# A change to a kernel

A Trainium2 kernel in raw Bass. Each change is traced through the code before it is run; then its result is given, and at the end why.

## The inputs

From the reference program:

~~~python
D_MODEL = 1024
BATCH = 1
SEQ = 256
DEPTH = 2
DEC_BATCH = 8
DEC_SEQ = 1
PAST_LEN = 2048
PAGE_SIZE = 128
HEAD_SIZE = 64
N_HEADS = D_MODEL // HEAD_SIZE
DECAY_LORA = 64
AAA_LORA = 64
GATE_LORA = 128
CONV_WIDTH = 31
D_FF = ((8 * D_MODEL // 3 + 127) // 128) * 128
N_EXPERTS = 8
TOP_K = 2
D_FF_EXPERT = D_FF // 2
N_RWKV = (DEPTH + 1) // 2
N_CONV = DEPTH // 2
RMS_EPS = 1e-6
LN_EPS = 1e-5
GN_EPS = 64e-5
kernel_name = "rwkv7_conformer_conv_hybrid_adaln_step"
~~~

The reference program's inputs, by name, type and shape:

~~~text
x_prompt: float32 [1, 256, 1024]
x_sample: float32 [8, 1, 1024]
state_wkv: float32 [1, 8, 16, 64, 64]
state_shift: float32 [1, 8, 1024]
state_conv: float32 [1, 8, 30, 1024]
c_prompt: float32 [1, 1024]
c_sample: float32 [8, 1024]
ada_w: float32 [2, 1024, 6144]
ada_b: float32 [2, 6144]
norm_mix_g: float32 [2, 1024]
norm_ffn_g: float32 [2, 1024]
rw_mu: float32 [1, 6, 1024]
rw_wr: float32 [1, 1024, 1024]
rw_wk: float32 [1, 1024, 1024]
rw_wv: float32 [1, 1024, 1024]
rw_wo: float32 [1, 1024, 1024]
rw_w0: float32 [1, 1024]
rw_w1: float32 [1, 1024, 64]
rw_w2: float32 [1, 64, 1024]
rw_a0: float32 [1, 1024]
rw_a1: float32 [1, 1024, 64]
rw_a2: float32 [1, 64, 1024]
rw_g1: float32 [1, 1024, 128]
rw_g2: float32 [1, 128, 1024]
rw_kk: float32 [1, 1024]
rw_ka: float32 [1, 1024]
rw_rk: float32 [1, 16, 64]
rw_lnx_g: float32 [1, 1024]
rw_lnx_b: float32 [1, 1024]
cv_pw1_w: float32 [1, 1024, 2048]
cv_pw1_b: float32 [1, 2048]
cv_dw_w: float32 [1, 31, 1024]
cv_dw_b: float32 [1, 1024]
cv_ln_g: float32 [1, 1024]
cv_ln_b: float32 [1, 1024]
cv_pw2_w: float32 [1, 1024, 1024]
cv_pw2_b: float32 [1, 1024]
ffn_w1: float32 [1, 1024, 2816]
ffn_w3: float32 [1, 1024, 2816]
ffn_w2: float32 [1, 2816, 1024]
moe_router_w: float32 [1, 1024, 8]
moe_router_b: float32 [1, 8]
moe_w1: float32 [1, 8, 1024, 1408]
moe_w3: float32 [1, 8, 1024, 1408]
moe_w2: float32 [1, 8, 1408, 1024]
final_g: float32 [1024]
final_ada_w: float32 [1024, 2048]
final_ada_b: float32 [2048]
~~~

## The kernel

This version passes the check below. Parts that the changes do not touch are left out, as marked.

~~~python
from contextlib import ExitStack
import concourse.bass as bass
from concourse import mybir
F32 = mybir.dt.float32
I32 = mybir.dt.int32
ALU = mybir.AluOpType
ACT = mybir.ActivationFunctionType
AX = mybir.AxisListType.X
D = 1024
NB = D // 128
SEQ = 256
NS = 8
T = SEQ + NS
NC = 1 + NS
C = 64
NCH = SEQ // C
CW = 31
TAPS = 18
NG = 1
NV = 6
NF = 22
NE = 8
FE = 11
CAP = 96
NJ = NE + (2 * T) // CAP
BIG = 4096.0
RMS_EPS, LN_EPS, GN_EPS = 1e-6, 1e-5, 64e-5
DECAY = -0.6065306597126334
# ... lines 29 to 34 left out
NPAR = _n
SLOT = 2048
MSLOT = 3 * D
# ... lines 38 to 45 left out
    for n, key in enumerate(then):
        plan.append((key, FE * 128 if key[0] == "down" else SLOT, order[n % 12]))
    late = [s for s in (order[(len(then) + n) % 12] for n in range(12)) if s < 8]
    plan += [(("pw1", n), SLOT, late[n]) for n in range(8)]
    plan += [(("pw2", n), SLOT, 8 + n) for n in range(4)]
    return plan, first
def build(nc, io):
    ctx = ExitStack()
    with ctx:
        arena = ctx.enter_context(nc.sbuf_tensor("arena", [128, 53100], F32))
        top = [0]
        def at(off, *shape):
            n = 1
            for s in shape:
                n *= s
            v = arena[:, off:off + n]
            if len(shape) == 2:
                v = v.rearrange("p (a b) -> p a b", a=shape[0])
            if len(shape) == 3:
                v = v.rearrange("p (a b c) -> p a b c", a=shape[0], b=shape[1])
            return v
        def keep(*shape):
            n = 1
            for s in shape:
                n *= s
            v = at(top[0], *shape)
            top[0] += n
            return v
# ... lines 74 to 77 left out
        ident = keep(128)
# ... lines 79 to 82 left out
        m_p = keep(128)
        m_pt = keep(128)
        m_32t = keep(128)
        m_64t = keep(128)
        scanm = keep(T)
        scr = keep(NB, T)
        rstd = keep(T)
        rtmp = keep(T)
        gain = keep(NB, NC)
        smt = keep(2, NB, NS)
        eps = keep(4)
        csil = keep(NB, NC)
        tg = keep(T)
        arow = keep(2, 512)
        id64 = keep(C)
        tri = keep(128)
        iota_c = keep(CAP)
        iota_e = keep(NE)
        eidx = keep(16)
        shb = keep(NB, NC)
        shf = keep(NB, NS)
        rwt = keep(NB, NE)
        rbr = keep(NE)
        tset = keep(2)
        base = top[0]
        ring1 = [at(base + SLOT * n, SLOT) for n in range(4)]
# ... lines 109 to 120 left out
        st = [at(ck + C * NB * n, NB, C) for n in range(26)]
        p_, pt_, m32, m64, pp_, ppt, p4_, p4t, tt_, ww_, xst, sast = st[:12]
        uu, nt, qbt, qkt, btm, ktm, vtm = (st[12 + 2 * n:14 + 2 * n] for n in range(7))
        s0st = at(ck + 1024 * 18, NB, C)
        sp0 = ck + 1024 * 19
        smp = at(sp0, 6 * NB, NS)
        sst = [at(sp0 + 384 + 512 * n, NS, C) for n in range(2)]
        sq1, sq2, sq3 = (at(sp0 + 384 + 1024 + 512 * n, NS, C) for n in range(3))
        ecl = at(sp0 + 384 + 2560, NB, NCH)
        assert sp0 + 384 + 2560 + 32 <= 53100
        yy = h[:, :, 1:T + 1]
        bonus = scr
        oo, scr2 = (at(ck + 2112 * n, NB, T) for n in (4, 5))
        gg = at(ck + C * NB * 26, NB, T)
        hsum = at(ck + C * NB * 26 + 2112, NB, 16)
        hrep = at(ck + C * NB * 26 + 2240, NB, 128)
        gsd = at(ck + C * NB * 26 + 3264, T)
        assert C * NB * 26 + 3264 + T <= 1024 * 18
        ring2 = [at(base + SLOT * n, SLOT) for n in range(12)]
# ... lines 140 to 149 left out
        NDG = (NF * T - 2 * T) // 128
# ... lines 151 to 159 left out
        mt0 = mo + 3072 + 1056 + 576 + 264 + 1024
# ... lines 161 to 170 left out
        flg = at(mt0 + 348, 16)
        pos = at(mt0 + 364, 16)
        jm = at(mt0 + 380, 16)
        rx = at(mt0 + 412, 3, 16)
        gx = at(mt0 + 460, 3, 16)
        jt = at(mt0 + 508, 3, 16)
        jobf = at(mt0 + 556, 8)
        mx = at(mt0 + 564, 6)
        silm = at(mt0 + 644, 2, CAP)
        assert mt0 + 644 + 192 <= 53100, mt0 + 964
        jobi = ctx.enter_context(nc.sbuf_tensor("jobi", [1, 8], I32))
        bank = [ctx.enter_context(nc.psum_tensor(f"bank{n}", [128, 512], F32)) for n in range(8)]
        SEMS = """consts masks c_in csil par_in x_in lora_in shift_in conv_in router_in ada_mm ada_row ada_tr ada_ev
            square norm_sum norm_root hmul hadd hsamp hscaled xx xi kk_sq rk_prod p1_ready expc zeros e_P e_PT
            e_M32 e_M64 e_U1 e_NT e_QBT e_QKT e_U2 e_U3 e_T4 e_U4 e_T5 e_U5 e_U6 e_P2 e_P2T e_P4 e_P4T e_P8
            e_Btm e_Ktm e_Vtm e_W e_W2 e_X e_SA e_Y e_S0 s_in s_out s_terms s_read s_fold heads_ready
            gn_square gn_sum gn_root gn_rstd gn_mid gn_out ff_up ff_h x_new glu_gate glu_mm conv_done tap
            tap_g tapped_g diag conv_mm conv_ev ln_mean ln_centered ln_square ln_root ln_scaled z_ready logits
            tokmajor tok_ev ranks_in ranked sel selg gath xe_ev w13 sil hev job y_ev sel_t selt_ev scat
            scat_ev curr curg x_job diff ediff joblist y_out shift_o wkv_o conv_o shb_ready table dve_chain
            pool_chain""".split()
        sems = {name: ctx.enter_context(nc.semaphore(name)) for name in SEMS}
        S = sems.__getitem__
        slot_in = [ctx.enter_context(nc.semaphore(f"slot_in{n}")) for n in range(12)]
        mslot_in = [ctx.enter_context(nc.semaphore(f"mslot_in{n}")) for n in range(FE)]
        cfull = [ctx.enter_context(nc.semaphore(f"chunk_bank_full{n}")) for n in range(4)]
        pfull = [ctx.enter_context(nc.semaphore(f"out_bank_full{n}")) for n in range(2)]
        pfree = [ctx.enter_context(nc.semaphore(f"out_bank_free{n}")) for n in range(2)]
        def wait(eng, name, val):
            if not (isinstance(val, int) and val <= 0):
                eng.wait_ge(sems[name], val)
        plan, n_first = plan_stream()
        piece_of, occupant, used = {}, {}, [0] * 12
        before = []
        for key, w, s in plan:
            used[s] += 1
            before.append(occupant.get(s))
            occupant[s] = key
            ring = ring1 if len(before) <= n_first else ring2
            piece_of[key] = (ring[s][:, 0:w], s, 16 * used[s])
        def pc(name, b, n=1):
            o = PCOL[name] + b
            return par[:, o:o + n]
        HEAD = """M MT X- q NT q P2 P2T q SA- q QBT U2 q P4 P4T q Y- q S- q QKT q U3
            q P8 sample_a q Btm U4 q Ktm q Vtm q T4 q W q sample_b U5 sample_a q T5 q W2 q U6 sample_b q""".split()
        STEPS, quarter, n_sa, n_sb = [], 4 * 6, 0, 0
        def ada_quarter():
            nonlocal quarter
            STEPS.append(("ada" if quarter % 4 == 3 else "quarter", quarter // 4, quarter % 4))
            quarter += 1
        for c in range(NCH):
            for nm in HEAD:
                if nm == "q":
                    ada_quarter()
                elif nm == "sample_a":
                    STEPS.append((nm, n_sa))
                    n_sa += 1
                elif nm == "sample_b":
                    STEPS.append((nm, n_sb))
                    n_sb += 1
                elif nm[-1] != "-":
                    STEPS.append(("prod", c, nm))
                elif c:
                    STEPS.append(("prod", c - 1, nm[:-1]))
        for nm in "q q X q q SA q q g2 Y S q q".split():
            if nm == "q":
                ada_quarter()
            else:
                STEPS.append((nm,) if nm == "g2" else ("prod", NCH - 1, nm))
        STEPS.append(("ada", 28, 3))
        GORD = [st_[1:] for st_ in STEPS if st_[0] == "prod"]
        GK = {key: k for k, key in enumerate(GORD)}
        LAST = {"M": "P", "MT": "M64", "S": "S0"}
        def gbank(c, nm):
            k = GK[c, nm]
            return bank[2 + k % 4], k % 4, k // 4 + 1
        def gfree(c, nm):
            k = GK[c, nm] - 4
            if k < 0:
                return None
            c, nm = GORD[k]
            return "e_" + LAST.get(nm, nm), c + 1 + (nm == "S")
        PORD = []
        for nm, k in (("lw1", 1), ("la1", 1), ("lg1", 1), ("w", NB), ("a", NB), ("k", NB), ("r", 4), ("kks", NB), ("r", NB),
                      ("v", 4), ("bon", NB), ("v", NB), ("smp", 3 * NB), ("g2", NB), ("gnm", NB), ("gnb", NB), ("wo", NB),
                      ("up", NF), ("down", NB), ("pw1", NB), ("pw2", NB)):
            PORD += [(nm, n) for n in range(k) if (nm, n) not in PORD]
        PK = {key: k for k, key in enumerate(PORD)}
        def pbank(key):
            k = PK[key]
            return bank[k % 2], k % 2, k // 2 + 1
        def pwait_full(eng, key):
            eng.wait_ge(pfull[pbank(key)[1]], pbank(key)[2])
        def pwait_taken(eng, key):
            eng.wait_ge(pfree[pbank(key)[1]], pbank(key)[2])
        def consumed(eng, key):
            kind, n = key
            if kind == "ada":
                eng.wait_ge(S("ada_mm"), n + 1)
            elif kind == "rkv":
                pwait_full(eng, ("krv"[n // 4], 2 * (n % 4) + 1))
            elif kind in ("wo", "pw2"):
                pwait_full(eng, (kind, 2 * n + 1))
            elif kind == "g2":
                pwait_full(eng, ("g2", NB - 1))
            elif kind == "up":
                eng.wait_ge(S("ff_up"), n + 1)
            elif kind == "pw1":
                eng.wait_ge(S("glu_mm"), n + 1)
            elif kind == "down":
                pwait_full(eng, ("down", n // 2))
        DIAGS = sorted({CW * m for m in range(NB - NV)} | {q for q in range(NDG, CW * (NB - NV), NDG)})
        TAPS_V = []
        for n in range(NG, NV, 2):
            TAPS_V += [(n + q, w) for w in range(CW) for q in range(min(2, NV - n))]
        TAP_AT = {t: k for k, t in enumerate(TAPS_V)}
        SCAT = (6, 2, 3, 7)
        TOK = [(0, 128), (128, 256), (256, T)]
        block = ctx.enter_context(nc.Block())
        @block.sync
        def _(sp):
            sp.dma_start(csil[:, :, :], io["c"]).then_inc(S("c_in"), 16)
            for n, (key, w, s) in enumerate(plan):
                if before[n]:
                    consumed(sp, before[n])
                if n == n_first:
                    sp.wait_ge(cfull[gbank(NCH - 1, "S")[1]], gbank(NCH - 1, "S")[2])
                dst, _, _ = piece_of[key]
                src = io[key[0]] if key[0] == "g2" else io[key[0]][key[1]]
                sp.dma_start(dst, src).then_inc(slot_in[s], 16)
                if n == 1:
                    sp.dma_start(par, io["par"]).then_inc(S("par_in"), 16)
                if n == 3:
                    sp.dma_start(x[:, :, :], io["x"]).then_inc(S("x_in"), 16)
                if n == 7:
                    sp.dma_start(shf[:, :, :], io["shift"]).then_inc(S("shift_in"), 16)
                    sp.dma_start(lo1[:, :, :], io["lo1"]).then_inc(S("lora_in"), 16)
                    sp.dma_start(lo2, io["lo2"]).then_inc(S("lora_in"), 16)
                if key == ("up", 8):
                    pwait_taken(sp, ("wo", NB - 1))
                    sp.dma_start(cbuf[:, :, 0:CW - 1], io["conv"]).then_inc(S("conv_in"), 16)
                    sp.dma_start(rwt[:, :, :], io["rw"]).then_inc(S("router_in"), 16)
                    sp.dma_start(rbr[0:1, :], io["rb"]).then_inc(S("router_in"), 16)
            last = {s: key for key, w, s in plan}
            for f in range(FE):
                for s in range(12):
                    if s * SLOT < (f + 1) * MSLOT and f * MSLOT < (s + 1) * SLOT:
                        consumed(sp, last[s])
                if (f + 1) * MSLOT > 12 * SLOT:
                    pwait_full(sp, ("pw2", NB - 1))
                    sp.wait_ge(S("conv_o"), 32)
                sp.dma_start(ring3[f], io["moe"][f]).then_inc(mslot_in[f], 16)
            def stream(expert, j):
                for f in range(FE):
                    sp.wait_ge(S("job"), (j - 1) * FE + f + 1)
                    sp.dma_start(ring3[f], io["moe"][bass.ds(expert * FE + f, 1), :, :]
                                 .rearrange("a p n -> (a p) n")).then_inc(mslot_in[f], 16)
            with sp.Fori(1, NE) as j:
                stream(j, j)
            sp.wait_ge(S("joblist"), 1)
            extra = sp.value_load(jobi[0:1, 0:1], min_val=0, max_val=NJ - NE)
            with sp.If(extra > 0):
                with sp.Fori(0, extra) as m:
                    expert = sp.value_load(jobi[0:1, bass.ds(m + 1, 1)], min_val=0, max_val=NE - 1)
                    stream(expert, m + NE)
            for n in range(NB):
                sp.wait_ge(S("hadd"), 4 * NB + n + 1)
                sp.wait_ge(S("hsamp"), 5)
                sp.dma_start(io["y"][:, n, :], scr[:, n, :]).then_inc(S("y_out"), 16)
            sp.wait_ge(S("y_out"), 16 * NB)
            sp.wait_ge(S("shift_o"), 16)
            sp.wait_ge(S("wkv_o"), 16)
            sp.wait_ge(S("s_out"), 16 * NB)
            sp.wait_ge(S("conv_o"), 32)
        @block.tensor
        def _(pe):
            def arrived(key):
                dst, s, v = piece_of[key]
                pe.wait_ge(slot_in[s], v)
                return dst
            def pstart(key):
                b, i, u = pbank(key)
                if u > 1:
                    pe.wait_ge(pfree[i], u - 1)
                return b
            def pdone(key, ins):
                ins.then_inc(pfull[pbank(key)[1]], 1)
            def ada(n, parts=range(4)):
                if n < 28:
                    wait(pe, "ada_row", n)
                    for p in parts:
                        w = arrived(("ada", 2 * n + p // 2)).rearrange("p (k c) -> p k c", k=4)
                        for kb in range(2):
                            k = 2 * p + kb
                            ins = pe.matmul(bank[6][0:NC, :], csil[:, k, :], w[:, k % 4, :], start=(k == 0),
                                            stop=(k == NB - 1))
                        if p % 2:
                            ins.then_inc(S("ada_mm"), 1)
                if n and n != 4 and 3 in parts:
                    m = n - 1
                    pe.wait_ge(S("ada_row"), m + 1)
                    wait(pe, "ada_ev", m)
                    for j in range(4):
                        o = (m % 2) * 4 * NC + j * NC
                        ins = pe.transpose(bank[7][:, o:o + NC], arow[0:NC, m % 2, j * 128:(j + 1) * 128],
                                           ident[0:NC, 0:NC])
                    ins.then_inc(S("ada_tr"), 1)
            sums = [0]
            def channel_sum(src, ready, blocks=range(NB), b=bank[7]):
                for z, k in enumerate(blocks):
                    ready(k)
                    ins = pe.matmul(b[:, 128:128 + T], ones, src[:, k, :], start=(z == 0), stop=(z == NB - 1))
                ins.then_inc(S("norm_sum"), 1)
            def squares(i):
                return lambda k: pe.wait_ge(S("square"), NB * (i - 1) + k + 1)
            def modulated(i):
                def ready(k):
                    pe.wait_ge(S("hadd"), NB * (i - 1) + k + 1)
                    if k == 0:
                        pe.wait_ge(S("hsamp"), i)
                return ready
            def dense(nm, keyf, rhs, blocks=range(NB), ready=None):
                for n in blocks:
                    b = pstart((nm, n))
                    w = arrived(keyf(n // 2)).rearrange("p (o k c) -> p o k c", o=2, k=NB)
                    for k in range(NB):
                        if ready and n == 0:
                            ready(k)
                        ins = pe.matmul(b[:, 0:T], w[:, n % 2, k, :], rhs(k), start=(k == 0), stop=(k == NB - 1))
                    pdone((nm, n), ins)
            def heads_sum(nm, src):
                for n in range(NB):
                    b = pstart((nm, n))
                    pdone((nm, n), pe.matmul(b[:, 0:T], bdones, src[:, n, :], start=True, stop=True))
            pe.wait_ge(S("csil"), 1)
            ada(0)
            pe.wait_ge(S("consts"), 1)
            ada(1)
            ada(2)
            channel_sum(scr, squares(1), b=bank[5])
            ada(3)
            pe.wait_ge(S("ada_row"), 4)
            pe.wait_ge(S("ada_ev"), 3)
            for j in range(4):
                o = 4 * NC + j * NC
                ins = pe.transpose(bank[7][:, o:o + NC], arow[0:NC, 1, j * 128:(j + 1) * 128], ident[0:NC, 0:NC])
            ins.then_inc(S("ada_tr"), 1)
            ada(4)
            ada(5)
            pe.wait_ge(S("lora_in"), 32)
            for q, (nm, lo, hi) in enumerate((("lw1", 0, 64), ("la1", 64, 128), ("lg1", 128, 256))):
                b = pstart((nm, 0))
                pe.wait_ge(S("xi"), q + 1)
                o = b[64:128, 0:T] if nm == "la1" else b[0:hi - lo, 0:T]
                for k in range(NB):
                    ins = pe.matmul(o, lo1[:, k, lo:hi], xi[q % 2][:, k, :], start=(k == 0), stop=(k == NB - 1))
# ... lines 427 to 436 left out
            dense("r", lambda m: ("rkv", 4 + m), lambda k: xi[0][:, k, :], range(4))
            pe.wait_ge(S("masks"), 1)
            pe.wait_ge(S("kk_sq"), 1)
            heads_sum("kks", scr)
# ... lines 441 to 446 left out
            NEED = {
# ... lines 448 to 451 left out
            def tiles(c, nm):
                i = c % 2
                a, b, k, r = (v[:, :, C * c:C * c + C] for v in (btt, att, ktt, rt))
                return {
                    "M": [(a, b)], "MT": [(b, a)], "NT": [(k, a)], "QBT": [(b, r)], "QKT": [(k, r)],
                    "P2": [(pt_, p_)], "P2T": [(p_, pt_)], "U2": [(pp_, uu[i])], "P4": [(ppt, pp_)],
                    "P4T": [(pp_, ppt)], "U3": [(p4_, uu[i])], "P8": [(p4t, p4_)], "U4": [(pp_, uu[i])],
                    "W": [(m32, tt_)], "U5": [(ww_, uu[i])], "W2": [(m64, tt_)], "U6": [(ww_, uu[i])],
                    "X": [(a, s0st), (nt[i], vtm[i])], "SA": [(uu[i], xst)],
                    "Y": [(s0st, r), (sast, qbt[i]), (vtm[i], qkt[i])], "S": [(btm[i], sast), (ktm[i], vtm[i])]}[nm]
            def turned(c, nm):
                b, k, v = (v[:, :, C * c:C * c + C] for v in (att, ktt, vt))
                return {"Btm": b, "Ktm": k, "Vtm": v, "T4": uu[c % 2], "T5": uu[c % 2]}.get(nm)
# ... lines 465 to 486 left out
                ins.then_inc(cfull[i], 1)
            for step in STEPS:
                if step[0] == "prod":
                    prod(step[1], step[2])
                elif step[0] == "g2":
                    w = arrived(("g2", 0))
                    for n in range(NB):
                        b = pstart(("g2", n))
                        pdone(("g2", n), pe.matmul(b[:, 0:T], w[:, n * 128:(n + 1) * 128], tg, start=True, stop=True))
                elif step[0] in ("quarter", "ada"):
                    ada(step[1], (step[2],))
                elif step[0] == "sample_a":
                    hp = step[1]
                    for z in range(2):
                        b = pstart(("smp", 3 * hp + z))
                        pe.wait_ge(S("s_terms"), 2 * hp + z + 1)
                        pdone(("smp", 3 * hp + z), pe.matmul(b[:, :], bdones, (sq1, sq2)[z].rearrange("p a b -> p (a b)"),
                                                             start=True, stop=True))
                else:
# ... lines 506 to 524 left out
            def hidden(nm, keyf, count, taken, full, ready):
                for n in range(count):
                    b, b2 = pstart((nm, n)), bank[4 + n % 2]
                    wait(pe, taken, n - 1)
                    w = arrived(keyf(n)).rearrange("p (o k c) -> p o k c", o=2, k=NB)
                    for k in range(NB):
# ... lines 531 to 560 left out
            def convolved(k):
                if k < NG:
                    pe.wait_ge(S("tap_g"), (k + 1) * CW)
                elif k < NV:
                    pe.wait_ge(S("tap"), TAP_AT[k, CW - 1] + 1)
                else:
                    pe.wait_ge(S("conv_ev"), k - NV + 1)
# ... lines 568 to 602 left out
            def gather(j):
                pe.wait_ge(S("sel"), j + 1)
                for g in range(2):
                    for q in range(4):
                        for t, (a, b_) in enumerate(TOK):
                            ins = pe.matmul(bank[4 + g][:, CAP * q:CAP * q + CAP],
                                            htm[0:b_ - a, t, 128 * (4 * g + q):128 * (4 * g + q) + 128],
                                            sel[0:b_ - a, t, :], start=(t == 0), stop=(t == 2))
                    ins.then_inc(S("gath"), 1)
            def down(j, f):
                pe.wait_ge(S("hev"), j * FE + f + 1)
                if f == 0:
                    wait(pe, "scat_ev", j * NB)
                for o in range(2):
                    ins = pe.matmul(bank[2 + o][0:CAP, :], he[:, f, :],
                                    ring3[f][:, 2 * D + 512 * o:2 * D + 512 * o + 512], start=(f == 0),
                                    stop=(f == FE - 1))
                ins.then_inc(S("job"), 1)
            def job(j):
# ... lines 622 to 636 left out
                pe.wait_ge(S("selg"), j + 1)
                wait(pe, "scat_ev", j * NB)
                for t, (a, b_) in enumerate(TOK):
                    ins = pe.transpose(bank[7][0:CAP, a:b_], selg[0:b_ - a, t, :], ident[0:b_ - a, 0:b_ - a])
# ... lines 641 to 643 left out
                for n in range(NB):
                    if n >= 4:
                        pe.wait_ge(S("scat_ev"), j * NB + n - 3)
                    pe.matmul(bank[SCAT[n % 4]][:, 0:T], yout[0:CAP, 128 * n:128 * n + 128], selt[0:CAP, :],
                              start=True, stop=True).then_inc(S("scat"), 1)
            gather(0)
            job(0)
# ... lines 651 to 659 left out
        def _(act):
            A = act.activation
            def taken(key, ins):
                ins.then_inc(pfree[pbank(key)[1]], 1)
            def pcopy(key, out, func=ACT.Copy, rows=128, cols=T, **kw):
                pwait_full(act, key)
                b = pbank(key)[0]
                taken(key, A(out, b[0:rows, 0:cols], func, **kw))
            def ada(n):
                if n >= 28:
                    return
                act.wait_ge(S("ada_mm"), 2 * n + 2)
                wait(act, "ada_tr", n - 1)
                A(arow[0:NC, n % 2, :], bank[6][0:NC, :], ACT.Copy).then_inc(S("ada_row"), 1)
            def norm(i, sums, shift, dst, after=None):
                if i == 5:
                    act.wait_ge(S("x_new"), 1)
                square(after)
                root(i, sums)
                shifted(i, shift, dst)
            tables = [0]
            def table(func):
                wait(act, "table", tables[0])
                tables[0] += 1
                A(tset[:, 1:2], tset[:, 0:1], func).then_inc(S("table"), 1)
            def square(after):
                table(ACT.Sqrt)
                for k in range(NB):
                    if after:
                        pwait_taken(act, (after, k))
                    A(scr[:, k, :], x[:, k, :], ACT.Square).then_inc(S("square"), 1)
            def root(i, sums):
                act.wait_ge(S("norm_sum"), sums)
                A(rtmp, bank[5 if i == 1 else 7][:, 128:128 + T], ACT.Sqrt, bias=eps[:, 0:1], scale=1.0 / D)\
                    .then_inc(S("norm_root"), 1)
            def shifted(i, shift, dst):
                for k in range(NB):
                    act.wait_ge(S("hmul"), (i - 1) * NB + k + 1)
                    A(dst(k)[:, 0:SEQ], dst(k)[:, 0:SEQ], ACT.Identity, bias=mod[:, shift + k, 0:1])\
                        .then_inc(S("hadd"), 1)
            act.wait_ge(S("c_in"), 16)
            A(csil[:, :, :], csil[:, :, :], ACT.Silu).then_inc(S("csil"), 1)
            hk = lambda k: h[:, k, 1:T + 1]
            ada(0)
            act.wait_ge(S("consts"), 1)
            ada(1)
            act.wait_ge(S("x_in"), 16)
            square(None)
            ada(2)
            root(1, 1)
            ada(3)
# ... lines 711 to 713 left out
            act.wait_ge(S("shb_ready"), 1)
            act.dma_start(io["shift_out"], shb[:, :, :]).then_inc(S("shift_o"), 16)
            pcopy(("lw1", 0), ex[0:64, 0, :], ACT.Tanh, rows=64)
            pwait_full(act, ("la1", 0))
            taken(("la1", 0), A(ex[64:128, 0, :], pbank(("la1", 0))[0][64:128, 0:T], ACT.Copy))
            pcopy(("lg1", 0), tg, ACT.Sigmoid)
# ... lines 720 to 744 left out
            COPY = {"P2": pp_, "P2T": ppt, "P4": p4_, "P4T": p4t, "P8": pp_, "Btm": btm, "Ktm": ktm, "Vtm": vtm,
                    "T4": tt_, "T5": tt_, "W": ww_, "W2": ww_, "X": xst, "SA": sast}
            for step in STEPS:
# ... lines 748 to 756 left out
                elif step[0] == "prod":
                    _, c, nm = step
                    if nm in COPY or nm == "Y":
# ... lines 760 to 762 left out
                        dst = dst[c % 2] if isinstance(dst, list) else dst
                        A(dst[:, :, :], b.rearrange("p (a b) -> p a b", a=NB), ACT.Copy).then_inc(S("e_" + nm), 1)
            act.wait_ge(S("e_S0"), NCH + 1)
            act.dma_start(io["wkv_out"], s0st[:, :, :]).then_inc(S("wkv_o"), 16)
# ... lines 767 to 812 left out
            def gathered(j):
                for g in range(2):
                    act.wait_ge(S("gath"), j * 2 + g + 1)
                    A(h[:, 4 * g:4 * g + 4, 0:CAP], bank[4 + g][:, 0:4 * CAP].rearrange("p (a b) -> p a b", a=4),
                      ACT.Copy).then_inc(S("xe_ev"), 1)
            def job(j):
# ... lines 819 to 827 left out
                for o in range(2):
                    A(yout[0:CAP, 512 * o:512 * o + 512], bank[2 + o][0:CAP, :], ACT.Copy).then_inc(S("y_ev"), 1)
                gathered(j + 1)
                act.wait_ge(S("sel_t"), j + 1)
                A(selt[0:CAP, :], bank[7][0:CAP, 0:T], ACT.Copy).then_inc(S("selt_ev"), 1)
            gathered(0)
            job(0)
# ... lines 835 to 843 left out
        def _(dve):
            chain = [0]
            def link(ins):
                chain[0] += 1
                ins.then_inc(S("dve_chain"), 1)
                dve.wait_ge(S("dve_chain"), chain[0])
            TT, TS, STT = dve.tensor_tensor, dve.tensor_scalar, dve.scalar_tensor_tensor
            def bc(v, n):
                return v.unsqueeze(2).to_broadcast([v.shape[0], v.shape[1], n])
            def mid(v, n):
                return v.unsqueeze(1).to_broadcast([v.shape[0], n, v.shape[1]])
            def ada(n):
                if n:
                    m = n - 1
                    dve.wait_ge(S("ada_tr"), m + 1)
                    o = (m % 2) * 4 * NC
                    TT(mod[:, 4 * m:4 * m + 4, :], bank[7][:, o:o + 4 * NC].rearrange("p (a b) -> p a b", a=4),
                       bc(adab[:, 4 * m:4 * m + 4], NC), ALU.add).then_inc(S("ada_ev"), 1)
            adab = par[:, PCOL["ada_b"]:PCOL["ada_b"] + 112]
            def norm(i, shift, scale, g, dst, wide):
                dve.wait_ge(S("ada_ev"), 4 if i == 1 else 28)
                link(STT(gain[:, :, :], mod[:, scale:scale + NB, :], 1.0, bc(g, NC), ALU.add, ALU.mult))
                link(TT(smt[:, 0, :, :], x[:, :, SEQ:T], gain[:, :, 1:NC], ALU.mult))
                if i > 1:
                    dve.wait_ge(S("norm_root"), i)
                    link(dve.reciprocal(rstd, rtmp))
                for k in range(NB):
                    STT(dst(k)[:, 0:SEQ], x[:, k, 0:SEQ], gain[:, k, 0:1], rstd[:, 0:SEQ], ALU.mult, ALU.mult)\
                        .then_inc(S("hmul"), 1)
                    if k == 0:
                        ins = TT(smt[:, 1, :, :], smt[:, 0, :, :], mid(rstd[:, SEQ:T], NB), ALU.mult)
                        ins.then_inc(S("hscaled"), 1)
                    if k == 1:
                        dve.wait_ge(S("hscaled"), i)
                        TT(wide, smt[:, 1, :, :], mod[:, shift:shift + NB, 1:NC], ALU.add).then_inc(S("hsamp"), 1)
            def residual(b, n, gate, done, bias=None):
                g0, gs = mod[:, gate + n, 0:1], mod[:, gate + n, 1:NC]
                if bias is None:
                    STT(x[:, n, 0:SEQ], b[:, 0:SEQ], g0, x[:, n, 0:SEQ], ALU.mult, ALU.add)
                    link(TT(smt[:, 0, n, :], b[:, SEQ:T], gs, ALU.mult))
                else:
                    TS(scr[:, n, 0:SEQ], b[:, 0:SEQ], bias, g0, ALU.add, ALU.mult)
                    link(STT(smt[:, 0, n, :], b[:, SEQ:T], bias, gs, ALU.add, ALU.mult))
                    TT(x[:, n, 0:SEQ], scr[:, n, 0:SEQ], x[:, n, 0:SEQ], ALU.add)
                done(TT(x[:, n, SEQ:T], smt[:, 0, n, :], x[:, n, SEQ:T], ALU.add))
            def taken(key):
                return lambda ins: ins.then_inc(pfree[pbank(key)[1]], 1)
            dve.wait_ge(S("consts"), 1)
            dve.memset(eps[:, 0:1], RMS_EPS)
            dve.memset(eps[:, 1:2], GN_EPS)
            dve.memset(eps[:, 2:3], LN_EPS)
            dve.memset(h[:, :, 0:1], 0.0)
            dve.wait_ge(S("par_in"), 16)
            for n in range(4):
                ada(n)
            dve.wait_ge(S("x_in"), 16)
            dve.wait_ge(S("norm_root"), 1)
            link(dve.reciprocal(rstd, rtmp))
            ada(4)
            norm(1, 0, 8, pc("norm_mix_g", 0, NB), lambda k: h[:, k, 1:T + 1], h[:, :, SEQ + 1:T + 1])
            dve.wait_ge(S("hadd"), NB)
            dve.wait_ge(S("shift_in"), 16)
            TT(xx[:, :, 0:SEQ], h[:, :, 0:SEQ], h[:, :, 1:SEQ + 1], ALU.subtract)
            TT(xx[:, :, SEQ:T], shf[:, :, :], h[:, :, SEQ + 1:T + 1], ALU.subtract).then_inc(S("xx"), 1)
            dve.wait_ge(S("xx"), 1)
            dve.tensor_copy(shb[:, :, :], h[:, :, SEQ:T + 1]).then_inc(S("shb_ready"), 1)
            def mixture(q, m, after):
                if after:
                    pwait_full(dve, after)
                for k in range(NB):
                    ins = STT(xi[q % 2][:, k, :], xx[:, k, :], pc("mu", m * NB + k), h[:, k, 1:T + 1],
                              ALU.mult, ALU.add)
                ins.then_inc(S("xi"), 1)
# ... lines 917 to 921 left out
            mixture(4, 0, ("lg1", 0))
            dve.wait_ge(S("masks"), 1)
            pwait_taken(dve, ("w", NB - 1))
            link(TS(lw[:, :, :], lw[:, :, :], DECAY, None, ALU.mult))
# ... lines 926 to 965 left out
            MASK = {"M": [(p_, m_p, "P")], "MT": [(pt_, m_pt, "PT"), (m32, m_32t, "M32"), (m64, m_64t, "M64")],
# ... lines 967 to 1026 left out
            def x_done():
                dve.tensor_copy(eps[:, 3:4], x[:, NB - 1, T - 1:T]).then_inc(S("x_new"), 1)
# ... lines 1029 to 1048 left out
            def convolve(upto):
                for k in range(done[0], upto):
                    n, w = taps[k]
                    if w == 0:
                        pwait_taken(dve, ("pw1", n))
                        ins = TS(zz[:, n, 0:SEQ], upad[:, n, 0:SEQ], dwp[:, n, 0:1], pc("dw_b", n), ALU.mult, ALU.add)
                    else:
                        dve.wait_ge(S("tap"), TAP_AT[n, w - 1] + 1)
                        ins = STT(zz[:, n, 0:SEQ], upad[:, n, w:w + SEQ], dwp[:, n, w:w + 1], zz[:, n, 0:SEQ],
                                  ALU.mult, ALU.add)
                    ins.then_inc(S("tap"), 1)
                done[0] = upto
# ... lines 1061 to 1087 left out
            for n in range(NB):
                pwait_full(dve, ("pw2", n))
                residual(pbank(("pw2", n))[0], n, 64, taken(("pw2", n)), bias=pc("pw2_b", n))
            pwait_taken(dve, ("pw2", NB - 1))
            pwait_taken(dve, ("pw2", NB - 2))
            norm(4, 72, 80, pc("norm_ffn_g", NB, NB), lambda k: h[:, k, 1:T + 1], h[:, :, SEQ + 1:T + 1])
            link(dve.memset(lg[:, :, :], 0.0))
# ... lines 1095 to 1098 left out
            def best(src, m, oh):
                link(dve.tensor_reduce(m, src[:, :, :], AX, ALU.max))
                link(TT(sc1[:, :, :], src[:, :, :], bc(m, NE), ALU.is_equal))
                link(TT(sc1[:, :, :], sc1[:, :, :], mid(iota_e, 3), ALU.mult))
                link(dve.tensor_reduce(cur[:, 0:3], sc1[:, :, :], AX, ALU.max))
                link(TT(oh[:, :, :], sc1[:, :, :], bc(cur[:, 0:3], NE), ALU.is_equal))
# ... lines 1105 to 1116 left out
            link(dve.tensor_copy(sc2[0:NS, 2:3, :], rk[0:NS, 2:3, 0:NE]))
            link(STT(sc1[:, :, :], sc2[:, :, :], BIG, msk[:, :, :], ALU.add, ALU.mult))
            link(TS(jr[:, :, 0:NE], sc1[:, :, :], -BIG, None, ALU.add))
            def pick(j):
                dve.tensor_copy(cur[:, 0:3].unsqueeze(2), jr[:, :, bass.ds(j, 1)]).then_inc(S("curr"), 1)
                dve.wait_ge(S("curr"), j + 1)
                for t in range(3):
                    ins = TS(sel[:, t, :], iota_c, cur[:, t:t + 1], None, ALU.is_equal)
                ins.then_inc(S("sel"), 1)
            pick(0)
            dve.wait_ge(S("ediff"), 1)
            link(TS(mx[:, 0:3], mx[:, 3:6], 1.0, None, ALU.add))
            link(dve.reciprocal(mx[:, 0:3], mx[:, 0:3]))
            link(TT(mx[:, 3:6], mx[:, 0:3], mx[:, 3:6], ALU.mult))
            link(TT(oh1[:, :, :], oh1[:, :, :], bc(mx[:, 0:3], NE), ALU.mult))
            link(TT(oh2[:, :, :], oh2[:, :, :], bc(mx[:, 3:6], NE), ALU.mult))
            link(TT(jg[:, :, 0:NE], oh1[:, :, :], oh2[:, :, :], ALU.add))
            for k in range(2):
                TS(rx[:, :, NE * k:NE * k + NE], sc1[:, :, :], -float(CAP * (k + 1)), None, ALU.add)
# ... lines 1136 to 1151 left out
            def job(j):
                dve.tensor_copy(cur[:, 3:6].unsqueeze(2), jg[:, :, bass.ds(j, 1)]).then_inc(S("curg"), 1)
                dve.wait_ge(S("curg"), j + 1)
                wait(dve, "sel_t", j)
                for t in range(3):
                    ins = TS(selg[:, t, :], iota_c, cur[:, t:t + 1], cur[:, 3 + t:4 + t], ALU.is_equal, ALU.mult)
# ... lines 1158 to 1161 left out
                for f in range(FE):
                    dve.wait_ge(S("sil"), j * FE + f + 1)
                    TT(he[:, f, :], bank[f % 2][:, CAP:2 * CAP], silm[:, f % 2, :], ALU.mult).then_inc(S("hev"), 1)
                for n in range(NB):
                    dve.wait_ge(S("scat"), j * NB + n + 1)
                    b = bank[SCAT[n % 4]]
                    STT(x[:, n, 0:SEQ], b[:, 0:SEQ], mod[:, 88 + n, 0:1], x[:, n, 0:SEQ], ALU.mult, ALU.add)
                    TT(smt[:, 0, n, :], b[:, SEQ:T], mod[:, 88 + n, 1:NC], ALU.mult).then_inc(S("scat_ev"), 1)
                dve.wait_ge(S("scat_ev"), j * NB + NB)
                TT(x[:, :, SEQ:T], smt[:, 0, :, :], x[:, :, SEQ:T], ALU.add).then_inc(S("x_job"), 1)
# ... lines 1172 to 1182 left out
        def _(pool):
            chain = [0]
            def link(ins):
                chain[0] += 1
                ins.then_inc(S("pool_chain"), 1)
                pool.wait_ge(S("pool_chain"), chain[0])
            AS = pool.affine_select
            def where(out, src, base_, step, cm, op=ALU.is_ge, fill=0.0):
                pat = [[step, out.shape[1]]] if isinstance(step, int) else step
                link(AS(out=out, in_=src, compare_op=op, fill=fill, base=base_, pattern=pat, channel_multiplier=cm))
            pool.memset(ones, 1.0)
            pool.memset(tset, 1.0)
            link(pool.memset(ident, 0.0))
            where(ident, ident, 0, -1, 1, ALU.not_equal, 1.0)
            pool.memset(shb[:, 0, 0:1], 0.0).then_inc(S("consts"), 1)
            pool.memset(bdones, 0.0)
            pool.memset(m_iu, 1.0)
            link(pool.memset(scanm, 1.0))
            for q in range(2):
                link(pool.memset(bdones[64 * q:64 * q + 64, 64 * q:64 * q + 64], 1.0))
            for c in range(NCH):
                pool.memset(scanm[:, C * c:C * c + 1], 0.0)
            link(pool.memset(scanm[:, SEQ:T], 0.0))
            where(tri, ones, -1, 1, -1)
# ... lines 1207 to 1217 left out
            where(m_p, m_pt, -1, -1, 1)
            where(m_pt, m_pt, -1, 1, -1)
            where(m_32t, m_32t, -1, 1, -1)
            where(m_su, bdones, -1, 1, -1)
            link(pool.tensor_tensor(m_64t, m_su, m_32t, ALU.subtract))
            link(pool.tensor_tensor(m_32t, m_32t, m_pt, ALU.subtract))
            for m in (m_su, m_p, m_pt, m_32t, m_64t):
                ins = pool.tensor_copy(m[64:128, 0:C], m[64:128, C:2 * C])
            link(ins)
            pool.iota(iota_c, pattern=[[1, CAP]], base=0, channel_multiplier=0, allow_small_or_imprecise_dtypes=True)
            pool.iota(iota_e, pattern=[[-1, NE]], base=NE, channel_multiplier=0, allow_small_or_imprecise_dtypes=True)
            pool.iota(eidx, pattern=[[0, 2], [1, NE]], base=0, channel_multiplier=0,
                      allow_small_or_imprecise_dtypes=True).then_inc(S("masks"), 1)
            pool.wait_ge(S("masks"), 1)
            pool.wait_ge(S("zeros"), 1)
            TTp = pool.tensor_tensor
            def vec(k, hp):
                return smp[:, k * NB + hp, :].unsqueeze(2).to_broadcast([128, NS, C])
            def load(hp):
                if hp >= 2:
                    pool.wait_ge(S("s_out"), 16 * (hp - 1))
                pool.dma_start(sst[hp % 2][:, :, :], io["state"][hp]).then_inc(S("s_in"), 16)
            def terms(hp):
                s = sst[hp % 2]
                pool.wait_ge(S("s_in"), 16 * (hp + 1))
                if hp:
                    pwait_full(pool, ("smp", 3 * hp - 1))
                TTp(sq1[:, :, :], s[:, :, :], vec(4, hp), ALU.mult).then_inc(S("s_terms"), 1)
                TTp(sq2[:, :, :], id64.unsqueeze(1).to_broadcast([128, NS, C]), vec(3, hp), ALU.mult)\
                    .then_inc(S("s_terms"), 1)
# ... lines 1248 to 1258 left out
            for step in STEPS:
                if step[0] == "sample_a":
# ... lines 1261 to 1273 left out
                    TTp(sq3[:, :, :], s[:, :, :], vec(0, hp), ALU.mult).then_inc(S("s_read"), 1)
                    pool.dma_start(io["state_out"][hp], s[:, :, :]).then_inc(S("s_out"), 16)
                    if hp + 1 < NB:
                        terms(hp + 1)
            pwait_full(pool, ("down", NB - 1))
            pdw = par[:, PCOL["dw"]:PCOL["dw"] + NB * CW]
            for q, end in zip(DIAGS, DIAGS[1:] + [CW * (NB - NV)]):
# ... lines 1281 to 1297 left out
                                .then_inc(S("tapped_g"), 1)
                            pool.wait_ge(S("tapped_g"), k + 1)
                            z = zz[:, n, 0:SEQ]
                            if w == 0:
                                ins = pool.tensor_copy(z, gtap[:, k % 2, :])
                            else:
                                pool.wait_ge(S("tap_g"), k)
                                ins = TTp(z, z, gtap[:, k % 2, :], ALU.add)
                            ins.then_inc(S("tap_g"), 1)
def _blocks(w):
    k, n = w.shape
    return w.reshape(k // 128, 128, n // 128, 128).transpose(2, 1, 0, 3)
def _rows(v):
    return v.reshape(-1, 128).T
def _cols(w):
    n = w.shape[1] // 512
    return w.reshape(2, 4, 128, n, 512).transpose(3, 0, 2, 1, 4).reshape(2 * n, 128, 4 * 512)
def _layout(np, a):
    f = {k: np.asarray(v) for k, v in a.items()}
# ... lines 1317 to 1347 left out
_OUTS = {"y": (128, NB, T), "shift_out": (128, NB, NC), "wkv_out": (128, NB, C), "state_out": (NB, 128, NS, C),
         "convp": (128, NB, CW - 1), "convs": (128, NB * NS, CW - 1)}
def kernel(**inputs):
# ... lines 1351 to 1355 left out
    io = {k: nc.dram_tensor("in_" + k, a.shape, mybir.dt.from_np(a.dtype), kind="ExternalInput").ap()
          for k, a in arrays.items()}
    io.update({k: nc.dram_tensor("out_" + k, s, F32, kind="ExternalOutput").ap() for k, s in _OUTS.items()})
# ... lines 1359 to 1370 left out
~~~

## The check

Each version is built for the chip and then run in the instruction-level simulator with its race detector on. The run must end, and the outputs must be finite and agree with the reference within bounds. A version can fail by a data race, a semaphore race, a deadlock, NaN or inf, wrong values, a read of memory that it has not written, or a refusal by the build. The simulator fills memory that was never written with NaN and refuses most reads of bytes that still belong to an earlier tile.

## Change 1, to the kernel above

~~~diff
--- before.py
+++ after.py
@@ -52,7 +52,7 @@
 def build(nc, io):
     ctx = ExitStack()
     with ctx:
-        arena = ctx.enter_context(nc.sbuf_tensor("arena", [128, 53100], F32))
+        arena = ctx.enter_context(nc.sbuf_tensor("arena", [128, 53600], F32))
         top = [0]
         def at(off, *shape):
             n = 1
@@ -91,7 +91,9 @@
         gain = keep(NB, NC)
         smt = keep(2, NB, NS)
         eps = keep(4)
-        csil = keep(NB, NC)
+        cin = keep(NB, NC)
+        csil = keep(NB, 32)
+        fold = keep(NC)
         tg = keep(T)
         arow = keep(2, 512)
         id64 = keep(C)
@@ -127,7 +129,7 @@
         sst = [at(sp0 + 384 + 512 * n, NS, C) for n in range(2)]
         sq1, sq2, sq3 = (at(sp0 + 384 + 1024 + 512 * n, NS, C) for n in range(3))
         ecl = at(sp0 + 384 + 2560, NB, NCH)
-        assert sp0 + 384 + 2560 + 32 <= 53100
+        assert sp0 + 384 + 2560 + 32 <= 53600
         yy = h[:, :, 1:T + 1]
         bonus = scr
         oo, scr2 = (at(ck + 2112 * n, NB, T) for n in (4, 5))
@@ -177,10 +179,10 @@
         jobf = at(mt0 + 556, 8)
         mx = at(mt0 + 564, 6)
         silm = at(mt0 + 644, 2, CAP)
-        assert mt0 + 644 + 192 <= 53100, mt0 + 964
+        assert mt0 + 644 + 192 <= 53600, mt0 + 964
         jobi = ctx.enter_context(nc.sbuf_tensor("jobi", [1, 8], I32))
         bank = [ctx.enter_context(nc.psum_tensor(f"bank{n}", [128, 512], F32)) for n in range(8)]
-        SEMS = """consts masks c_in csil par_in x_in lora_in shift_in conv_in router_in ada_mm ada_row ada_tr ada_ev
+        SEMS = """czero consts masks c_in csil par_in x_in lora_in shift_in conv_in router_in ada_mm ada_row ada_tr ada_ev
             square norm_sum norm_root hmul hadd hsamp hscaled xx xi kk_sq rk_prod p1_ready expc zeros e_P e_PT
             e_M32 e_M64 e_U1 e_NT e_QBT e_QKT e_U2 e_U3 e_T4 e_U4 e_T5 e_U5 e_U6 e_P2 e_P2T e_P4 e_P4T e_P8
             e_Btm e_Ktm e_Vtm e_W e_W2 e_X e_SA e_Y e_S0 s_in s_out s_terms s_read s_fold heads_ready
@@ -211,17 +213,17 @@
         def pc(name, b, n=1):
             o = PCOL[name] + b
             return par[:, o:o + n]
-        HEAD = """M MT X- q NT q P2 P2T q SA- q QBT U2 q P4 P4T q Y- q S- q QKT q U3
-            q P8 sample_a q Btm U4 q Ktm q Vtm q T4 q W q sample_b U5 sample_a q T5 q W2 q U6 sample_b q""".split()
-        STEPS, quarter, n_sa, n_sb = [], 4 * 6, 0, 0
-        def ada_quarter():
-            nonlocal quarter
-            STEPS.append(("ada" if quarter % 4 == 3 else "quarter", quarter // 4, quarter % 4))
-            quarter += 1
+        HEAD = """M MT X- q NT P2 P2T q SA- q QBT U2 P4 P4T q Y- S- QKT q U3
+            P8 sample_a Btm U4 Ktm Vtm q T4 q W q sample_b U5 sample_a q T5 q W2 q U6 sample_b""".split()
+        STEPS, half, n_sa, n_sb = [], 2 * 6, 0, 0
+        def ada_half():
+            nonlocal half
+            STEPS.append(("ada" if half % 2 else "half", half // 2, half % 2))
+            half += 1
         for c in range(NCH):
             for nm in HEAD:
                 if nm == "q":
-                    ada_quarter()
+                    ada_half()
                 elif nm == "sample_a":
                     STEPS.append((nm, n_sa))
                     n_sa += 1
@@ -232,12 +234,12 @@
                     STEPS.append(("prod", c, nm))
                 elif c:
                     STEPS.append(("prod", c - 1, nm[:-1]))
-        for nm in "q q X q q SA q q g2 Y S q q".split():
+        for nm in "q X q SA q g2 Y S q".split():
             if nm == "q":
-                ada_quarter()
+                ada_half()
             else:
                 STEPS.append((nm,) if nm == "g2" else ("prod", NCH - 1, nm))
-        STEPS.append(("ada", 28, 3))
+        STEPS.append(("ada", 28, 1))
         GORD = [st_[1:] for st_ in STEPS if st_[0] == "prod"]
         GK = {key: k for k, key in enumerate(GORD)}
         LAST = {"M": "P", "MT": "M64", "S": "S0"}
@@ -289,7 +291,7 @@
         block = ctx.enter_context(nc.Block())
         @block.sync
         def _(sp):
-            sp.dma_start(csil[:, :, :], io["c"]).then_inc(S("c_in"), 16)
+            sp.dma_start(cin[:, :, :], io["c"]).then_inc(S("c_in"), 16)
             for n, (key, w, s) in enumerate(plan):
                 if before[n]:
                     consumed(sp, before[n])
@@ -355,26 +357,27 @@
                 return b
             def pdone(key, ins):
                 ins.then_inc(pfull[pbank(key)[1]], 1)
-            def ada(n, parts=range(4)):
+            def folded(m):
+                pe.wait_ge(S("ada_row"), m + 1)
+                wait(pe, "ada_ev", m)
+                for j in range(4):
+                    o = (m % 2) * 4 * NC + j * NC
+                    for g in range(4):
+                        c = j * 128 + 32 * g
+                        ins = pe.matmul(bank[7][32 * g:32 * g + 32, o:o + NC], arow[:, m % 2, c:c + 32], fold,
+                                        start=True, stop=True)
+                ins.then_inc(S("ada_tr"), 1)
+            def ada(n, halves=range(2)):
                 if n < 28:
                     wait(pe, "ada_row", n)
-                    for p in parts:
-                        w = arrived(("ada", 2 * n + p // 2)).rearrange("p (k c) -> p k c", k=4)
-                        for kb in range(2):
-                            k = 2 * p + kb
-                            ins = pe.matmul(bank[6][0:NC, :], csil[:, k, :], w[:, k % 4, :], start=(k == 0),
-                                            stop=(k == NB - 1))
-                        if p % 2:
-                            ins.then_inc(S("ada_mm"), 1)
-                if n and n != 4 and 3 in parts:
-                    m = n - 1
-                    pe.wait_ge(S("ada_row"), m + 1)
-                    wait(pe, "ada_ev", m)
-                    for j in range(4):
-                        o = (m % 2) * 4 * NC + j * NC
-                        ins = pe.transpose(bank[7][:, o:o + NC], arow[0:NC, m % 2, j * 128:(j + 1) * 128],
-                                           ident[0:NC, 0:NC])
-                    ins.then_inc(S("ada_tr"), 1)
+                    for p in halves:
+                        w = arrived(("ada", 2 * n + p)).rearrange("p (k c) -> p k c", k=4)
+                        for g in range(4):
+                            ins = pe.matmul(bank[6][32 * g:32 * g + 32, :], csil[:, 4 * p + g, :], w[:, g, :],
+                                            start=(p == 0), stop=(p == 1))
+                        ins.then_inc(S("ada_mm"), 1)
+                if n and n != 4 and 1 in halves:
+                    folded(n - 1)
             sums = [0]
             def channel_sum(src, ready, blocks=range(NB), b=bank[7]):
                 for z, k in enumerate(blocks):
@@ -409,12 +412,7 @@
             ada(2)
             channel_sum(scr, squares(1), b=bank[5])
             ada(3)
-            pe.wait_ge(S("ada_row"), 4)
-            pe.wait_ge(S("ada_ev"), 3)
-            for j in range(4):
-                o = 4 * NC + j * NC
-                ins = pe.transpose(bank[7][:, o:o + NC], arow[0:NC, 1, j * 128:(j + 1) * 128], ident[0:NC, 0:NC])
-            ins.then_inc(S("ada_tr"), 1)
+            folded(3)
             ada(4)
             ada(5)
             pe.wait_ge(S("lora_in"), 32)
@@ -493,7 +491,7 @@
                     for n in range(NB):
                         b = pstart(("g2", n))
                         pdone(("g2", n), pe.matmul(b[:, 0:T], w[:, n * 128:(n + 1) * 128], tg, start=True, stop=True))
-                elif step[0] in ("quarter", "ada"):
+                elif step[0] in ("half", "ada"):
                     ada(step[1], (step[2],))
                 elif step[0] == "sample_a":
                     hp = step[1]
@@ -670,7 +668,7 @@
                     return
                 act.wait_ge(S("ada_mm"), 2 * n + 2)
                 wait(act, "ada_tr", n - 1)
-                A(arow[0:NC, n % 2, :], bank[6][0:NC, :], ACT.Copy).then_inc(S("ada_row"), 1)
+                A(arow[:, n % 2, :], bank[6][:, :], ACT.Copy).then_inc(S("ada_row"), 1)
             def norm(i, sums, shift, dst, after=None):
                 if i == 5:
                     act.wait_ge(S("x_new"), 1)
@@ -698,7 +696,8 @@
                     A(dst(k)[:, 0:SEQ], dst(k)[:, 0:SEQ], ACT.Identity, bias=mod[:, shift + k, 0:1])\
                         .then_inc(S("hadd"), 1)
             act.wait_ge(S("c_in"), 16)
-            A(csil[:, :, :], csil[:, :, :], ACT.Silu).then_inc(S("csil"), 1)
+            act.wait_ge(S("czero"), 1)
+            A(csil[:, :, 0:NC], cin[:, :, :], ACT.Silu).then_inc(S("csil"), 1)
             hk = lambda k: h[:, k, 1:T + 1]
             ada(0)
             act.wait_ge(S("consts"), 1)
@@ -888,6 +887,7 @@
                 done(TT(x[:, n, SEQ:T], smt[:, 0, n, :], x[:, n, SEQ:T], ALU.add))
             def taken(key):
                 return lambda ins: ins.then_inc(pfree[pbank(key)[1]], 1)
+            dve.memset(csil[:, :, :], 0.0).then_inc(S("czero"), 1)
             dve.wait_ge(S("consts"), 1)
             dve.memset(eps[:, 0:1], RMS_EPS)
             dve.memset(eps[:, 1:2], GN_EPS)
@@ -1193,7 +1193,10 @@
             pool.memset(ones, 1.0)
             pool.memset(tset, 1.0)
             link(pool.memset(ident, 0.0))
+            link(pool.memset(fold, 0.0))
             where(ident, ident, 0, -1, 1, ALU.not_equal, 1.0)
+            for c in range(4):
+                where(fold, fold, -32 * c, -1, 1, ALU.not_equal, 1.0)
             pool.memset(shb[:, 0, 0:1], 0.0).then_inc(S("consts"), 1)
             pool.memset(bdones, 0.0)
             pool.memset(m_iu, 1.0)
~~~

### Trace

1. The diff, hunk by hunk.
 - `arena` grows from 53100 to 53600 fp32 columns, and two asserts follow it.
 - `cin` (72 columns), a wider `csil` (`NB, 32`, 256 columns) and `fold` (9 columns) are kept.
 - Semaphore `czero` is added.
 - `HEAD`, the tail list and the final step change from quarters to halves, with `half` starting at 12.
 - The sync engine loads `cin` instead of `csil`.
 - PE `ada` writes four 32-partition groups of bank 6. `folded(m)` replaces the transposes into bank 7.
 - ACT copies all 128 rows of bank 6 to `arow`, and runs Silu from `cin` into `csil`.
 - DVE zeroes `csil`. Pool builds `fold`.

2. Column use. Old `csil` took 8*9 = 72. The new names take 72 + 256 + 9 = 337, so every later offset moves up by 265. All later views hang on `top` and `base`, so they shift together, and the asserts check the ends. Inside the arena the layout is consistent.

3. Does the arena fit in SBUF? Old: 53100*4 = 212400 bytes per partition. `jobi` adds 32 bytes, or 128 if padded, giving at most 212528. The Trainium skill gives 224 KiB active per partition on trn2, less a 16 KiB DMA-descriptor scratch, so about 208 KiB = 212992. The old total fits with under 600 bytes left. New: 53600*4 = 214400 bytes, already 1408 over before `jobi`. The kernel issues DMAs from Pool (`pool.dma_start(sst[...])`), so the scratch is in use. The first allocation in `build` asks for more than is stated to be usable. This is a build refusal, subject to the "about" in the skill's figure.

4. Is `csil` written before PE reads it? DVE `memset(csil)` increments `czero` as its first instruction. ACT waits `c_in` 16 and `czero` 1, then writes columns 0..8 of each block. PE waits `csil` 1. Columns 9..31 are zero, so all 32 rows of each bank 6 group are finite.

5. Bank 6 accumulation. For p=0, g=0..3 write partitions 32g..32g+31 with `start=True`; for p=1 they add with `start=False`. The skill has `first_mm` clear bits per bank and 32-partition quadrant, so the four open groups stay apart. Each output is [32, 512], one bank. Group g holds blocks k=g and k=4+g, and the weight view `(k c)` with k=4 matches `w[:, g, :]`. Reuse for n waits `ada_row` n, and ACT waits `ada_mm` 2n+2, so the two engines are ordered. The increment sits on the last matmul, and the skill states matmuls complete in program order.

6. Is `fold` right? Pool links the memset, then for c=0..3 places 1.0 where p - i - 32c = 0, i in 0..8. So `fold[32c+i, i] = 1`. `folded` computes arow.T @ fold, output partition 32g+m being channel 128j+32g+m, column i the sum over four groups. That is the full contraction followed by the transpose. `consts` comes after it on Pool, behind linked waits, and PE waits `consts` before `ada(1)`, the first to call `folded`. This closes.

7. `arow` reuse: ACT for n waits `ada_tr` n-1, which follows `folded(n-2)`, the last reader of slot n%2. Columns o = (m%2)*36 of bank 7 are guarded by `wait(pe, "ada_ev", m)`.

8. Step count, old: HEAD held 20 `q`, times 4 chunks = 80, plus 8 in the tail = 88 quarters from 24, ending at 112 = 28*4. The appended `("ada", 28, 3)` then flushed block 27.

9. Step count, new. First HEAD line: `q` after X-, P2T, SA-, P4T, QKT, which is 5. Second line: after Vtm, T4, W, the second sample_a, T5, W2, which is 6. Total 11, times 4 = 44, from 12 to 55. That already covers n = 6..27, since 56 halves make 28 blocks.

10. The tail `q X q SA q g2 Y S q` holds 4 more: half 56 gives ("half", 28, 0), 57 ("ada", 28, 1), 58 ("half", 29, 0), 59 ("ada", 29, 1). Then `("ada", 28, 1)` is appended once more. Is n = 29 harmless? On PE, `if n < 28` skips the matmuls, but `if n and n != 4 and 1 in halves` has no upper bound, so `folded(28)` runs. It waits `ada_row` >= 29. ACT's `ada` returns at `n >= 28`, so `ada_row` stops at 28. PE would wait for ever if the program were built.

11. What DVE does with n = 29: its `ada` forms `mod[:, 112:116, :]` and `adab[:, 112:116]`. `adab` is 112 columns wide, so that slice lies outside it. The step dispatch that calls it is among the left-out lines; if it treats every "ada" step alike, the builder meets an empty or out-of-range operand while tracing.

12. The earlier manual part is intact: `folded(3)` keeps the waits `ada_row` 4 and `ada_ev` 3, and `ada(4)` skips its own fold because n != 4.

13. Ranking. The arithmetic of the fold holds. Two faults stand: the arena exceeds usable SBUF by at least 1408 bytes, at the first allocation, and the schedule emits four halves too many, which hangs PE on `ada_row` 29 or puts an out-of-range slice in front of the builder. The build comes before any run, so a refusal is the likeliest first failure. If the allocator permits the size and the slice, a hang on PE follows on every schedule.

Verdict before the run: the build refuses it (chance of passing: 3 in 100).

### Result

The version was refused by the build.

~~~text
AssertionError: ran out of SBUF while allocating tensor arena (dt.float32[128, 53600]); need 214400B, have 212863B (base=16481, top=229344)
  line 1362, in kernel: build(nc, io)
  line 55, in build: arena = ctx.enter_context(nc.sbuf_tensor("arena", [128, 53600], F32))
~~~

## Trying a fix

Step 3 found this fault: `arena` needs 53600*4 = 214400B against 212863B, before `jobi`. The 265 extra columns must shrink, since offsets cannot be checked from print. Step 10's second fault is also mended: `HEAD` must hold ten `q` per chunk, because 40 + 4 = 44 halves.

~~~diff
--- before.py
+++ after.py
@@ -53,5 +53,5 @@
     ctx = ExitStack()
     with ctx:
-        arena = ctx.enter_context(nc.sbuf_tensor("arena", [128, 53600], F32))
+        arena = ctx.enter_context(nc.sbuf_tensor("arena", [128, 53132], F32))
         top = [0]
         def at(off, *shape):
@@ -92,6 +92,6 @@
         smt = keep(2, NB, NS)
         eps = keep(4)
-        cin = keep(NB, NC)
-        csil = keep(NB, 32)
+        cin = at(top[0], NB, NC)
+        csil = keep(NB * NC + 32 - NC)
         fold = keep(NC)
         tg = keep(T)
@@ -130,5 +130,5 @@
         sq1, sq2, sq3 = (at(sp0 + 384 + 1024 + 512 * n, NS, C) for n in range(3))
         ecl = at(sp0 + 384 + 2560, NB, NCH)
-        assert sp0 + 384 + 2560 + 32 <= 53600
+        assert sp0 + 384 + 2560 + 32 <= 53132
         yy = h[:, :, 1:T + 1]
         bonus = scr
@@ -180,5 +180,5 @@
         mx = at(mt0 + 564, 6)
         silm = at(mt0 + 644, 2, CAP)
-        assert mt0 + 644 + 192 <= 53600, mt0 + 964
+        assert mt0 + 644 + 192 <= 53132, mt0 + 964
         jobi = ctx.enter_context(nc.sbuf_tensor("jobi", [1, 8], I32))
         bank = [ctx.enter_context(nc.psum_tensor(f"bank{n}", [128, 512], F32)) for n in range(8)]
@@ -215,5 +215,5 @@
             return par[:, o:o + n]
         HEAD = """M MT X- q NT P2 P2T q SA- q QBT U2 P4 P4T q Y- S- QKT q U3
-            P8 sample_a Btm U4 Ktm Vtm q T4 q W q sample_b U5 sample_a q T5 q W2 q U6 sample_b""".split()
+            P8 sample_a Btm U4 Ktm Vtm q T4 q W q sample_b U5 sample_a q T5 W2 q U6 sample_b""".split()
         STEPS, half, n_sa, n_sb = [], 2 * 6, 0, 0
         def ada_half():
@@ -374,5 +374,6 @@
                         w = arrived(("ada", 2 * n + p)).rearrange("p (k c) -> p k c", k=4)
                         for g in range(4):
-                            ins = pe.matmul(bank[6][32 * g:32 * g + 32, :], csil[:, 4 * p + g, :], w[:, g, :],
+                            o = NC * (4 * p + g)
+                            ins = pe.matmul(bank[6][32 * g:32 * g + 32, :], csil[:, o:o + 32], w[:, g, :],
                                             start=(p == 0), stop=(p == 1))
                         ins.then_inc(S("ada_mm"), 1)
@@ -698,5 +699,5 @@
             act.wait_ge(S("c_in"), 16)
             act.wait_ge(S("czero"), 1)
-            A(csil[:, :, 0:NC], cin[:, :, :], ACT.Silu).then_inc(S("csil"), 1)
+            A(cin[:, :, :], cin[:, :, :], ACT.Silu).then_inc(S("csil"), 1)
             hk = lambda k: h[:, k, 1:T + 1]
             ada(0)
@@ -888,5 +889,5 @@
             def taken(key):
                 return lambda ins: ins.then_inc(pfree[pbank(key)[1]], 1)
-            dve.memset(csil[:, :, :], 0.0).then_inc(S("czero"), 1)
+            dve.memset(csil[:, NB * NC:NB * NC + 32 - NC], 0.0).then_inc(S("czero"), 1)
             dve.wait_ge(S("consts"), 1)
             dve.memset(eps[:, 0:1], RMS_EPS)
~~~

`csil` takes 95 columns and `fold` 9, so offsets move by 32 and the arena needs 212528B; `jobi` still fits. Each 32-column window reads the next blocks' values in its last 23 columns, finite rows that `fold` multiplies by zero. The zeroed tail serves the last windows. Halves end at 55, and half 55 still follows `g2`. Left-out dispatch lines and the simulator's handling of four column groups in bank 6 are the remaining risks. Chance of passing: 80 in 100.

The patched version passed the check.

The run confirms that 53132 columns and `jobi` are accepted and that the outputs agree with the reference; the patched version was not run on a chip. The patch cures the size. It gives up the separate `cin` buffer and the zero padding within each block of `csil`. No run tested the `HEAD` hunk alone, so the hang is not proven. By the count alone another `q` of `HEAD` could have gone instead.

## Why change 1 failed

The message gives the rule: one partition's tensors must fit between `base` and `top`, and an arena that does not fit is refused where it is allocated, here at the first allocation in `build`. Until the change, 53100 columns took 212400 B and left 463 B.

The second fault's rule comes from the code: the units that the step lists emit must cover the work, and none may wait for a count that no engine gives. The old 88 quarters ended at exactly 28 * 4.

On a chip. The build refuses this version, so no program exists and nothing reaches a chip.

The trace in hindsight. The forecast was right, and step 3 decided it. The message's limit makes the true shortfall 1537 B; the step's "already 1408 over" held as a lower bound, and its doubt about the skill's "about" is settled.

Steps 9 and 10 recount correctly: halves 12 to 59 are emitted, and 55 is the last that uses a weight piece. No run showed this second fault by itself, since the build refused the failing version first and the patched version has ten `q` per chunk. Step 11 rests on the left-out DVE dispatch.

To carry over. When a change enlarges an SBUF allocation, compare the new total in bytes per partition with the room between `base` and `top`, here 129 B less than what remains after the DMA scratch, before tracing the rest. When interleaved work is regrouped into larger units, recount the units that the step lists emit.
